# A change to a kernel

A Trainium2 kernel in raw Bass. Each change is traced through the code before it is run; then its result is given, and at the end why.

## The inputs

From the reference program:

~~~python
D_MODEL = 1024
BATCH = 1
SEQ = 256
DEPTH = 2
GRID_W = 64
CTX_LEN = 256
ROPE_BASE = 10000.0
EPS = 1e-6
N_MOD = 6
N_EVEN = (DEPTH + 1) // 2
N_ODD = DEPTH // 2
ATTN_BLK = 128
CONV_W = 4
CONV_PAD = (2, 1)
MLA_HEADS = 8
MLA_NOPE = 64
MLA_ROPE = 32
MLA_QK = MLA_NOPE + MLA_ROPE
MLA_V = 64
MLA_Q_RANK = 384
MLA_KV_RANK = 256
LRU_WIDTH = 512
LRU_BLOCKS = 8
LRU_BLOCK_DIM = LRU_WIDTH // LRU_BLOCKS
LRU_C = 8.0
AB_IN = MLA_Q_RANK + MLA_KV_RANK + MLA_ROPE + 2 * LRU_WIDTH
AB_OUT = MLA_HEADS * MLA_V + LRU_WIDTH
SWA_HEADS = 8
SWA_KV_HEADS = 2
SWA_HD = 64
WINDOW = 128
SSD_HEADS = 8
SSD_HD = 64
SSD_INNER = SSD_HEADS * SSD_HD
SSD_STATE = 128
SSD_GROUPS = 2
SSD_CHUNK = 128
SSD_CONV_DIM = SSD_INNER + 2 * SSD_GROUPS * SSD_STATE
CD_IN = SWA_HEADS * SWA_HD + 2 * SWA_KV_HEADS * SWA_HD + SSD_INNER + SSD_CONV_DIM + 2 * SSD_HEADS
CD_OUT = SWA_HEADS * SWA_HD + SSD_INNER
N_EXPERTS = 32
N_GROUPS = 4
EXPERTS_PER_GROUP = N_EXPERTS // N_GROUPS
TOP_K = 2
~~~

The reference program's inputs, by name, type and shape:

~~~text
x: float32 [1, 256, 1024]
c: float32 [1, 1024]
ctx: float32 [1, 256, 1024]
c_ctx: float32 [1024]
ada_w: float32 [2, 1024, 6144]
ada_b: float32 [2, 6144]
norm1_g: float32 [2, 1024]
norm2_g: float32 [2, 1024]
ab_w_in: float32 [1, 1024, 1696]
ab_w_out: float32 [1, 1024, 1024]
mla_q_norm_g: float32 [1, 384]
mla_w_q_up: float32 [1, 384, 768]
mla_kv_norm_g: float32 [1, 256]
mla_w_kv_up: float32 [1, 256, 1024]
mla_q_head_g: float32 [1, 96]
mla_k_head_g: float32 [1, 96]
lru_conv_w: float32 [1, 4, 512]
lru_conv_b: float32 [1, 512]
lru_w_a: float32 [1, 2, 8, 64, 64]
lru_b_a: float32 [1, 2, 512]
lru_w_x: float32 [1, 2, 8, 64, 64]
lru_b_x: float32 [1, 2, 512]
lru_lambda: float32 [1, 2, 512]
cd_w_in: float32 [1, 1024, 2320]
cd_w_out: float32 [1, 1024, 1024]
swa_q_head_g: float32 [1, 64]
swa_k_head_g: float32 [1, 64]
swa_sink: float32 [1, 8]
ssd_conv_w: float32 [1, 4, 1024]
ssd_conv_b: float32 [1, 1024]
ssd_a_log: float32 [1, 2, 8]
ssd_dt_bias: float32 [1, 2, 8]
ssd_d: float32 [1, 2, 8]
ssd_norm_g: float32 [1, 512]
router_w: float32 [1024, 32]
router_b: float32 [32]
moe_w_gate: float32 [2, 32, 1024, 512]
moe_w_up: float32 [2, 32, 1024, 512]
moe_w_down: float32 [2, 32, 512, 1024]
~~~

## The kernel

This version passes the check below. Parts that the changes do not touch are left out, as marked.

~~~python
import numpy as np
from contextlib import ExitStack
import concourse.bass as bass
from concourse import mybir
F32 = mybir.dt.float32
I32 = mybir.dt.int32
U32 = mybir.dt.uint32
ALU = mybir.AluOpType
ACT = mybir.ActivationFunctionType
AX = mybir.AxisListType
P = 128
D = 1024
KC = D // P
SEQ = 256
NT = 4
LT = SEQ // P
# ... lines 17 to 19 left out
BANK = 512
QR, KVR, RP = 384, 256, 32
NH, NOPE, QK, VD = 8, 64, 96, 64
# ... lines 23 to 27 left out
NE, NG, EPG, TOPK, DE = 32, 4, 8, 2, 512
MB = 32
MAXB = [(n * TOPK) // MB + NE for n in (2 * SEQ, SEQ)]
# ... lines 31 to 33 left out
class Chain:
    def __init__(self, engine, sem):
        self.engine, self.sem, self.n = engine, sem, 0
    def step(self, ins):
        self.n += 1
        ins.then_inc(self.sem, 1)
        self.engine.wait_ge(self.sem, self.n)
    def go(self, ins):
        self.n += 1
        ins.then_inc(self.sem, 1)
# ... lines 44 to 53 left out
class Core:
    def __init__(self, nc, ctx, ins, outs):
# ... lines 56 to 71 left out
        self.bound = sb("bound", 2 * NE + 2, I32, 1)
        self.slot = sb("slot", 2 * NT, U32)
        self.wsel = sb("wsel", 2 * NT)
        self.ps = [ctx.enter_context(nc.psum_tensor(f"bank{b}", [P, BANK], F32)) for b in range(8)]
        self.mod = nc.dram_tensor("mod", [2, 2 * NMOD * D], F32).ap()
        self.sorted_out = nc.dram_tensor("sorted_out", [(MAXB[0] + 1) * MB, D], F32).ap()
# ... lines 78 to 92 left out
    def hold_clock(self, out, n):
        width = out.shape[1] // P
        for _ in range(n):
            self.nc.tensor.matmul(out.rearrange("p (a f) -> p a f", f=P), self.ident[:],
                                  self.ident[:].unsqueeze(1).to_broadcast([P, width, P]), start=True, stop=True, skip_group_check=True)
class Modulation:
    CH = NMOD * D // BANK
    Q = P // 32
    def __init__(self, c, segments, ring, tables, condk):
        self.c, self.segments = c, segments
        self.chunks = [(layer, ch) for layer, lo, hi in segments for ch in range(lo, hi)]
# ... lines 104 to 114 left out
    def spread_columns(self, done):
        step, v = self.c.dve_chain.step, self.c.nc.vector
# ... lines 117 to 119 left out
        self.c.nc.vector.sem_inc(done, 1)
    def load_weights(self, engine, a, done):
        layer, ch = self.chunks[a]
        w = self.c.i["ada_w"].rearrange("l (p k) m -> p l k m", k=KC)[:, layer]
        engine.dma_start(self.ring[a % len(self.ring)], w[:, :, ch * BANK:(ch + 1) * BANK]).then_inc(done, 16)
    def rows_of(self, table, q, first, end):
        return table[32 * q:32 * q + 2, first * P:end * P].rearrange("s (ch n) -> s ch n", n=P)
    def load_tables(self, engine, done):
        i, Q = self.c.i, self.Q
        for q in range(Q):
            at = 0
            for layer, lo, hi in self.segments:
                src = i["ada_b"][layer].rearrange("(ch q n) -> q ch n", q=Q, n=P)[q]
                engine.dma_start(self.rows_of(self.bias, q, at, at + hi - lo), src[lo:hi].partition_broadcast(2)).then_inc(done, 16)
                at += hi - lo
            for pair in range(len(self.scales) // 2):
                layer, ch = self.chunks[self.scales[2 * pair]]
                src = i[f"norm{ch // 6 + 1}_g"][layer].rearrange("(ch q n) -> q ch n", q=Q, n=P)[q]
                engine.dma_start(self.rows_of(self.gain, q, 2 * pair, 2 * pair + 2), src.partition_broadcast(2)).then_inc(done, 16)
    def product(self, a, bank, part=0):
# ... lines 140 to 145 left out
    def finish(self, a, bank, done, part=0):
        v = self.c.nc.vector
        row = self.bias[:, a * P:(a + 1) * P]
        last = v.tensor_tensor(row, self.c.ps[bank][:, part * P:part * P + P], row, ALU.add)
# ... lines 150 to 154 left out
    def store(self, engine, done):
        for q in range(self.Q):
            at = 0
            for layer, lo, hi in self.segments:
                dst = self.c.mod[:, layer * NMOD * D:(layer + 1) * NMOD * D].rearrange("s (ch q n) -> q s ch n", q=self.Q, n=P)[q]
                engine.dma_start(dst[:, lo:hi], self.rows_of(self.bias, q, at, at + hi - lo)).then_inc(done, 16)
                at += hi - lo
def first_stage(c, md, first_chunk, other_chunks):
# ... lines 163 to 203 left out
    with nc.Block() as block:
# ... lines 205 to 237 left out
        def _(pe):
# ... lines 239 to 265 left out
            c.hold_clock(c.ps[1][:, 2 * P:4 * P], 5)
# ... lines 267 to 311 left out
def mod_row(c, stream, layer, slot, n=1):
    at = (layer * NMOD + slot) * D
# ... lines 314 to 319 left out
    nc, step = c.nc, c.dve_chain.step
# ... lines 321 to 323 left out
    nc, step = c.nc, c.dve_chain.step
# ... lines 325 to 338 left out
    nc, step = c.nc, c.dve_chain.step
# ... lines 340 to 348 left out
    nc, step = c.nc, c.dve_chain.step
# ... lines 350 to 359 left out
    nc, step = c.nc, c.dve_chain.step
# ... lines 361 to 388 left out
        self.sp = [c.scr[:, 15272 + 8 * j:15280 + 8 * j] for j in range(3)]
# ... lines 390 to 403 left out
def project_lru_stage(c, m, w_in, md, ada_in):
    nc, i = c.nc, c.i
    S = c.sem
# ... lines 407 to 422 left out
        S(x) for x in ("log_a_ready", "tanh_ready", "a_ready", "root_in_ready", "root_ready", "lru_gate_gelu"))
# ... lines 424 to 432 left out
    with nc.Block() as block:
# ... lines 434 to 451 left out
        def _(pool):
            zero_pads(c, m.xrp, 4)
            pool.sem_inc(pads, 1)
# ... lines 455 to 549 left out
        def _(dve):
            step, go, v = c.dve_chain.step, c.dve_chain.go, nc.vector
# ... lines 552 to 565 left out
            def scan(d):
# ... lines 567 to 569 left out
                if d == 0:
                    dve.sem_inc(scaled_in, 1)
                turn = slice(None, None, -1) if d else slice(None)
                for stream in (1, 0):
                    cols = slice(stream * SEQ, (stream + 1) * SEQ)
                    end = SEQ if d else 2 * SEQ - 1
                    for j in range(4):
                        go(v.tensor_tensor_scan(out[:, j, cols][:, turn], a[:, j, cols][:, turn], b[:, j, cols][:, turn],
                                                0.0 if stream else out[:, j, end:end + 1], ALU.mult, ALU.add))
# ... lines 579 to 581 left out
            dve.sem_inc(lam_e, 1)
# ... lines 583 to 586 left out
            for j in range(4):
                dve.wait_ge(out_a, j + 1)
                conv_channels(c, m.xc, m.xrp, j, [cb[:, 4 * w + j:4 * w + j + 1] for w in range(4)], cb[:, 16 + j:17 + j], 4)
                dve.sem_inc(conv_ready, 1)
# ... lines 591 to 616 left out
def mla_stage(c, m, md, ada_in, used, next_chunks):
    nc, i = c.nc, c.i
    S = c.sem
    lat_mean, lat_root, lat_norm, lat_turned, cq_t, ckv_t = (
        S(x) for x in ("latent_mean", "latent_root", "latent_normed", "latent_turned", "cq_turned_copied", "ckv_turned_copied"))
    up_squared, gains_set = S("up_squared"), S("gain_columns_set")
    up, up_out, mean_r, root_r, head_ready, head_turned, head_copied = (
        S(x) for x in ("up_product", "up_copied", "head_mean", "head_root", "head_ready", "head_turned", "head_t_copied"))
# ... lines 625 to 642 left out
    with nc.Block() as block:
# ... lines 644 to 669 left out
        def _(pe):
# ... lines 671 to 700 left out
            c.hold_clock(c.ps[0][:], 1)
# ... lines 702 to 726 left out
        def _(act):
# ... lines 728 to 756 left out
            for n in range(N):
# ... lines 758 to 765 left out
                act.sem_inc(head_copied, 1)
# ... lines 767 to 771 left out
        def _(dve):
            step, go, v = c.dve_chain.step, c.dve_chain.go, nc.vector
            v.tensor_scalar(lat, lat, 1.0 / KVR, EPS, ALU.mult, ALU.add).then_inc(lat_mean, 1)
            dve.wait_ge(small_in, 16 * 7)
            for which, g in enumerate((m.qg, m.kg)):
                halves = g[:, NOPE:].rearrange("p (a two f) -> p a two f", a=2, two=2)
                for two in range(2):
                    by_axis = halves[:, :, two, :].unsqueeze(1).to_broadcast([P, 2 * LT, 2, RP // 4])
                    go(v.tensor_tensor(m.turns[which][:, two],
# ... lines 781 to 793 left out
            for n in range(N):
# ... lines 795 to 814 left out
                dve.sem_inc(head_ready, 1)
# ... lines 816 to 826 left out
def attention_stage(c, units, q_of, k_of, v_of, scale, dst_t, p, pt, sink=None, mask=None, sp_work=None, sp_end=None, md=None, out=None, store_rows=None, ada_in=None, freed=None, norm=None):
# ... lines 828 to 842 left out
    out_after = out.after if out else {}
# ... lines 844 to 849 left out
    with nc.Block() as block:
# ... lines 851 to 883 left out
        def _(pe):
# ... lines 885 to 909 left out
            for j in range(pairs):
# ... lines 911 to 932 left out
                for u in (2 * j, 2 * j + 1):
                    if mask and j < min(out_after):
                        c.hold_clock(c.ps[7][:], 1)
# ... lines 936 to 970 left out
        def _(dve):
            step = c.dve_chain.step
            def maximum(u):
# ... lines 974 to 989 left out
                dve.sem_inc(nmax_r, 1)
# ... lines 991 to 1001 left out
            for u in range(n):
# ... lines 1003 to 1008 left out
                step(nc.vector.reciprocal(den, den))
                nc.vector.tensor_scalar(p[:, u % 4, k0 * P:T], p[:, u % 4, k0 * P:T], den, None, ALU.mult).then_inc(p_ready, 1)
                if u + 2 < n:
                    maximum(u + 2)
# ... lines 1013 to 1018 stand in the diff
                        dve.wait_ge(ada_product, a + 1)
                        md.finish(a, 7, ada_done, part)
                    if j in out_after:
                        if out_before(j) == 0:
# ... lines 1023 to 1028 left out
RING = 3
YB = 4
class Output:
    def __init__(self, c, layer, tiles, after, left, wo, halves, gates_at, tmps_at, wo_in):
        self.c, self.layer, self.wo, self.halves, self.wo_in = c, layer, wo, halves, wo_in
        self.units = [(t, q) for t in tiles for q in range(2)]
        self.after, self.left = after, left
# ... lines 1036 to 1039 left out
    def load_gates(self, engine):
        for s in self.streams:
            engine.dma_start(self.gates[s], mod_row(self.c, s, self.layer, 2)).then_inc(self.gate_in, 16)
# ... lines 1043 to 1053 left out
class MoE:
    def __init__(self, c, layer):
        self.layer = layer
        self.nt = nt = NT if layer == 0 else LT
# ... lines 1058 to 1063 left out
        self.down_in = [c.sem(f"down_in{j}") for j in range(RING)]
        self.last_gu_in, self.last_down_in = ([c.sem(f"last_{name}_{half}_in") for half in ("first", "second")] for name in ("gate_up", "down"))
        self.semaphores = [self.small_in, self.rows_in, self.gate_in, self.cols_in, *self.gu_in, *self.down_in, *self.last_gu_in, *self.last_down_in]
# ... lines 1067 to 1072 left out
        self.before = cut(c.scr, 320, 2, P)
# ... lines 1074 to 1090 left out
        self.prior, self.spare = c.scr[:, 1960:1992], c.scr[:, 1992:2024]
        self.nb_col, self.key_col, self.prior_col, self.e_col, self.place_col, self.back_col = (c.scr[:, j:j + 1] for j in range(1950, 1956))
        self.modcol = cut(c.scr, 3024 if layer else 1868, 2, 2, KC)
# ... lines 1094 to 1099 left out
        self.summed = layer == 1
        if self.summed:
# ... lines 1102 to 1112 left out
        self.pick_0, self.hit_0 = (cut(c.scr, j * nt * MB, nt, MB) for j in range(2))
# ... lines 1114 to 1120 left out
        self.spare_down = {RING + a: (place, c.sem(f"spare_down_in{a}")) for a, place in enumerate(places[:1 + layer])}
# ... lines 1122 to 1124 left out
def output_front_stage(c, m, tiles, ahead, out, sp_work):
    nc, nt = c.nc, m.nt
    S = c.sem
    product, taken = S("out_product"), S("out_added")
    means, roots, scaled, turned, ht_ready, ht_odd, h_ready = (
        S(x) for x in ("square_means", "roots_ready", "rows_scaled", "x_turned", "ht_ready", "ht_odd", "h_ready"))
# ... lines 1131 to 1137 stand in the diff
        ahead_rows, ahead_col, places = c.ps[4][:, 0:NE], c.ps[5][0:NE, 0:1], c.bank(6, 3, NE)
    streams = range(nt // LT)
    last_stream = nt // LT - 1
    ss, rest = m.sum_sq, [t for t in tiles if t >= ahead]
    W = LT * P
    left_units = [out.units[u] for u, _ in out.left]
    last_tile, first_tile, left = nt - 1, left_units[0][0], len(out.left)
    def spread(ap, n):
        return ap.unsqueeze(len(ap.shape)).to_broadcast([*ap.shape, n])
    with nc.Block() as block:
        @block.sync
        def _(sp):
            sp_work(sp)
            sp.wait_ge(product, left)
            load_matrix(c, m, sp, 1, 1, "moe_w_gate")
            if m.layer == 0:
# ... lines 1154 to 1163 stand in the diff
            pool.wait_ge(m.rows_in, 16 * len(streams))
            for t in tiles:
                g = m.rows[t // LT]
                pool.wait_ge(turned, 4 * (t // LT) + 4)
                step(nc.gpsimd.tensor_tensor(c.h[:, t, :], c.h[:, t, :], g[:, 1, :], ALU.mult))
                nc.gpsimd.tensor_tensor(c.h[:, t, :], c.h[:, t, :], g[:, 0, :], ALU.add).then_inc(h_ready, 1)
            pool.wait_ge(h_ready, nt)
        @block.scalar
        def _(act):
            def root(t):
                if t >= first_tile:
                    act.wait_ge(taken, 2 * (t - first_tile) + 2)
# ... lines 1176 to 1198 left out
        def _(pe):
# ... lines 1200 to 1221 left out
            for n, (t, q) in enumerate(left_units):
                out.product(out.left[n][0], (n + 1) % 4, out.left[n][1]).then_inc(product, 1)
                if n == (0 if last_stream else left - 1):
# ... lines 1225 to 1233 left out
            c.hold_clock(c.ps[3][:], 1 if last_stream else 2)
            turn(last_tile)
            pe.wait_ge(taken, left)
            c.hold_clock(c.ps[3][:], 1)
# ... lines 1238 to 1244 left out
            if m.summed:
                for t in tiles:
                    for half in range(2):
                        nc.tensor.matmul(m.sum_banks[t][half][:], c.ident[:], c.x[:, t, half * BANK:(half + 1) * BANK], start=True, stop=False,
                                         skip_group_check=True)
            else:
# ... lines 1251 to 1256 stand in the diff
                last = nc.tensor.matmul(rank[:, t + 1:nt + 1, :], every, m.oh[:, t:t + 1, :].to_broadcast([P, nt - t, NE]),
                                        start=False, stop=t == nt - 1)
            last.then_inc(ranked, 1)
            if m.summed:
                pe.wait_ge(weights_ready, 1)
# ... lines 1262 to 1265 left out
            spare = c.ps[1][:, 2 * P:4 * P] if m.summed else c.ps[7][:]
            c.hold_clock(spare, 1 if m.summed else 2)
            pe.wait_ge(compared, 1)
            nc.tensor.matmul(ahead_rows, m.before[0:NE, 1, :], m.ahead[0:NE, :], start=True, stop=True)
# ... lines 1270 to 1279 stand in the diff
            def scale(t):
                if t >= ahead:
                    dve.wait_ge(roots, t - ahead + 1)
                step(v.reciprocal(ss[:, t:t + 1], ss[:, t:t + 1]))
                v.tensor_scalar(c.h[:, t, :], c.x[:, t, :], ss[:, t:t + 1], None, ALU.mult).then_inc(scaled, 1)
# ... lines 1285 to 1288 left out
            go(v.memset(m.gs[:, :, :], -BIG))
            go(v.memset(m.zero, 0.0))
            go(v.memset(m.oh_and_none[:, nt, :], 0.0))
            go(v.tensor_scalar(m.steps, m.count[:, 0:nt * P // MB], float(MB), None, ALU.mult))
# ... lines 1293 to 1295 left out
            for e, key in enumerate((3.0 * BIGKEY, -2.0 * BIGKEY, 2.0 * BIGKEY, -BIGKEY, BIGKEY)[0:RING + len(m.spare_down)]):
                go(v.memset(m.prior[:, e:e + 1], key))
            wait()
            for row, col in ((m.prior, m.prior_col), (m.count, m.e_col)):
                step(v.tensor_tensor(m.spare[0:NE, :], row[0:NE, :], c.ident[0:NE, 0:NE], ALU.mult))
                step(v.tensor_reduce(col[0:NE], m.spare[0:NE, :], AX.X, ALU.add))
            if m.summed:
# ... lines 1303 to 1305 left out
            def add(n):
                dve.wait_ge(product, n + 1)
                if n:
                    dve.wait_ge(taken, n)
                out.add(out.left[n][0], (n + 1) % 4, out.tmps[1]).then_inc(taken, 1)
# ... lines 1311 to 1327 left out
            for t in range(nt):
                for g in range(NG):
                    go(v.max(m.top[:, t, g, :], m.bi[:, t, g * EPG:(g + 1) * EPG]))
            wait()
            step(v.tensor_tensor(m.gs[:, 0:nt, 0:NG], m.top[:, 0:nt, :, 0], m.top[:, 0:nt, :, 1], ALU.add))
            for t in range(nt):
                go(v.max(m.best[:, t, :], m.gs[:, t, :]))
            wait()
            for t in range(nt):
                go(v.max_index(m.which[:, t, :], m.best[:, t, :], m.gs[:, t, :]))
# ... lines 1338 to 1344 left out
            for t in range(nt):
                go(v.max(m.best[:, t, :], m.bi[:, t, :]))
            wait()
            for t in range(nt):
                go(v.max_index(m.which[:, t, :], m.best[:, t, :], m.bi[:, t, :]))
# ... lines 1350 to 1360 left out
            dve.sem_inc(weights_ready, 1)
# ... lines 1362 to 1366 left out
            go(v.scalar_tensor_tensor(m.key, m.nb, float(MB), m.prior, ALU.mult, ALU.add))
            step(v.tensor_tensor(m.spare[0:NE, :], m.nb[0:NE, :], c.ident[0:NE, 0:NE], ALU.mult))
            step(v.tensor_reduce(m.nb_col[0:NE], m.spare[0:NE, :], AX.X, ALU.add))
# ... lines 1370 to 1372 left out
            v.tensor_tensor(m.pick_0, m.hit_0, m.oh[:, 0:nt, 0:1].to_broadcast([P, nt, MB]), ALU.mult).then_inc(picked, 1)
            dve.wait_ge(load_ranks, 1)
            for place, back, at in ((m.place_col[0:NE], m.back_col[0:NE], ahead_col),
                                    (m.place[0:NE, :], m.back[0:NE, :], ahead_rows[0:NE, :])):
                step(v.tensor_scalar(back, at, -2.0, 2.0 * NE - 1.0, ALU.mult, ALU.add))
                go(v.scalar_tensor_tensor(place, at, 2.0, back, ALU.mult, ALU.min))
            wait()
# ... lines 1380 to 1394 stand in the diff
        dst, src, done = m.down[j], c.i[name].rearrange("l e (p k) n -> l p e (k n)", k=DE // P), m.down_in[j]
    else:
        dst, src, done = m.gu[j][:, int(name == "moe_w_up")], c.i[name].rearrange("l e (p k) n -> l p e (k n)", k=KC), m.gu_in[j]
    sp.dma_start(dst.rearrange("p k n -> p (k n)"), src[m.layer][:, at, :].rearrange("p e n -> p (e n)")).then_inc(done, 16)
def load_half(c, m, sp, e, j, name, half, done):
    at = slice(e, e + 1) if isinstance(e, int) else bass.ds(e, 1)
    dst, k = (m.down[j], DE // P) if name == "moe_w_down" else (m.gu[j][:, int(name == "moe_w_up")], KC)
    n = dst.shape[2]
    src = c.i[name].rearrange("l e (p k) n -> l p e (k n)", k=k)[m.layer][:, at, half * k // 2 * n:(half + 1) * k // 2 * n]
    sp.dma_start(dst[:, half * k // 2:(half + 1) * k // 2, :].rearrange("p k n -> p (k n)"), src.rearrange("p e n -> p (e n)")).then_inc(done, 16)
def load_gate_up_half(c, m, sp, e, j, half, done):
    load_half(c, m, sp, e, j, "moe_w_gate", half, done)
    load_half(c, m, sp, e, j, "moe_w_up", half, done)
def load_spare_down(c, m, sp, e):
    src = c.i["moe_w_down"].rearrange("l e (p k) n -> l e p (k n)", k=DE // P)[m.layer, e]
# ... lines 1410 to 1417 left out
def load_gate_up(c, m, sp, e, j):
    load_matrix(c, m, sp, e, j, "moe_w_gate")
    load_matrix(c, m, sp, e, j, "moe_w_up")
def load_expert(c, m, sp, e, j):
    load_gate_up(c, m, sp, e, j)
    load_matrix(c, m, sp, e, j, "moe_w_down")
def load_rows(c, m, sp):
    for s in range(m.nt // LT):
        sp.dma_start(m.rows[s].rearrange("p a b -> p (a b)"), mod_row(c, s, m.layer, 3, 2)).then_inc(m.rows_in, 16)
def load_tables(c, m, sp):
    at = (m.layer * NMOD + 3) * D
# ... lines 1429 to 1431 left out
    if m.summed:
        for q in range(CB):
            at = (m.layer * NMOD + 5) * D + q * (D // CB)
# ... lines 1435 to 1440 left out
def gather_rows(c, m, pick, tiles):
    DQ = D // CB
    for t in tiles:
        for q in range(CB):
            last = c.nc.tensor.matmul(c.ps[0][MB * q:MB * q + MB, 0:DQ], pick[:, t, :], c.h[:, t, q * DQ:(q + 1) * DQ],
                                      start=t == 0, stop=t == m.nt - 1)
    return last
def turn_gathered(c, m):
    return c.nc.vector.transpose(m.xt, c.bank(0, MB, KC).rearrange("p j k -> p k j"))
def slots_of_rows(c, m):
    step, v, nt = c.dve_chain.step, c.nc.vector, m.nt
# ... lines 1452 to 1455 left out
    if m.summed:
# ... lines 1457 to 1459 left out
def experts_stage(c, m, used=()):
    nc, nt = c.nc, m.nt
    S = c.sem
    gathered, xt_ready, gu_first, gu_product, silu_r, hm_ready, hmt_ready, y_product, y_copied = (
        S(x) for x in ("rows_gathered", "rows_turned", "gate_up_first_half", "gate_up_product", "silu_ready", "hidden_ready", "hidden_turned",
                       "down_product", "block_out_copied"))
    rest_stored = S("last_blocks_stored")
    y_stored = [S(f"block_out_stored{j}") for j in range(YB)]
    hits, picked, moved_on = S("slot_hits"), S("rows_picked"), S("slots_moved_on")
    all_stored, released, slots_known = S("all_blocks_stored"), S("slot_part_free"), S("slots_known")
    last_block = MAXB[m.layer]
    FQ, DQ = DE // CB, D // CB
    ROUNDS = NE // RING
    def bound(engine, e, low, high):
        at = slice(e, e + 1) if isinstance(e, int) else bass.ds(e, 1)
        return engine.value_load(c.bound[0:1, at], min_val=low, max_val=high)
    def total(engine):
        return bound(engine, NE, NE, last_block)
    with nc.Block() as block:
        @block.sync
        def _(sp):
            spare = range(RING, RING + len(m.spare_down))
            def refill(place, j):
                end = bound(sp, place - (RING - 1), 1, last_block)
                e = place if isinstance(place, int) and place in spare else bound(sp, place + (NE + 2), 0, NE - 1)
                if isinstance(place, int) and place == RING:
                    for half in range(2):
                        sp.wait_ge((gu_first, gu_product)[half], end)
                        sp.sem_inc(released, 1)
                        load_gate_up_half(c, m, sp, e, j, half, m.gu_in[j])
                    return
                sp.wait_ge(gu_product, end)
                sp.sem_inc(released, 1)
# ... lines 1493 to 1497 left out
            def refill_down(place, j):
                end = bound(sp, place - (RING - 1), 1, last_block)
                e = bound(sp, place + (NE + 2), 0, NE - 1)
                sp.wait_ge(y_product, end)
                sp.sem_inc(released, 1)
                if isinstance(place, int) and place == NE - 1:
                    for half in range(2):
                        load_half(c, m, sp, e, j, "moe_w_down", half, m.last_down_in[half])
                else:
                    load_matrix(c, m, sp, e, j, "moe_w_down")
            for place in range(RING, 2 * RING):
                refill(place, place - RING)
                if place not in spare:
# ... lines 1511 to 1522 left out
        @block.tensor
        def _(pe):
            def gather():
                gather_rows(c, m, m.pick, range(nt)).then_inc(gathered, 1)
# ... lines 1527 to 1540 stand in the diff
                with pe.Fori(first, end) as b:
                    pe.wait_ge(xt_ready, b + 1)
                    if place_last:
                        pe.wait_ge(picked, b + 2)
                        gather()
                    for half in range(2):
# ... lines 1547 to 1552 left out
                        if place_0 and half == 0:
                            last.then_inc(gu_first, 1)
                    last.then_inc(gu_product, 1)
                    if not place_last:
                        pe.wait_ge(picked, b + 2)
# ... lines 1558 to 1560 left out
                    for half in range(2):
                        if down_waits[half]:
                            pe.wait_ge(*down_waits[half])
                        for k in range(half * DE // P // 2, (half + 1) * DE // P // 2):
                            for q in range(CB):
# ... lines 1566 to 1571 stand in the diff
                for j in range(RING):
                    expert(r * RING + j, j, r)
            for e in range(ROUNDS * RING, NE):
                expert(e, e % RING, e // RING)
        @block.scalar
        def _(act):
            act.sem_inc(y_copied, 1)
            act.wait_ge(slots_known, 1)
            but_one = bound(act, NE + 1, NE - 1, last_block - 1)
# ... lines 1581 to 1592 left out
            for j in range(YB):
                act.sem_inc(y_stored[j], 16)
            with act.Fori(0, quads) as r:
                for j in range(YB):
                    block_out(r * YB + j, j, y_stored[j], r * 16 + 16)
                act.sem_inc(rest_stored, 16 * YB)
            act.sem_inc(rest_stored, 16)
# ... lines 1600 to 1605 left out
            act.sem_inc(all_stored, 1)
        @block.vector
        def _(dve):
            v = nc.vector
            def begin_picks():
                dve.sem_inc(gathered, 1)
                dve.sem_inc(hits, 1)
                dve.sem_inc(picked, 1)
                v.tensor_scalar(m.cur, m.cur, float(-MB), None, ALU.add).then_inc(moved_on, 1)
                dve.wait_ge(moved_on, 1)
            def pick(n):
# ... lines 1617 to 1619 left out
                v.tensor_tensor(m.pick, m.hit[:, 0], m.hit[:, 1], ALU.add).then_inc(picked, 1)
                v.tensor_scalar(m.cur, m.cur, float(-MB), None, ALU.add).then_inc(moved_on, 1)
                dve.wait_ge(moved_on, n + 1)
            def turn_rows():
                turn_gathered(c, m).then_inc(xt_ready, 1)
            dve.sem_inc(xt_ready, 1)
            slots_of_rows(c, m)
            dve.sem_inc(slots_known, 1)
            begin_picks()
            pick(1)
            with dve.Fori(0, total(dve)) as b:
# ... lines 1631 to 1634 left out
                dve.wait_ge(gathered, b + 2)
                turn_rows()
                pick(b + 2)
def experts_sum_stage(c, m, out):
    nc, nt = c.nc, m.nt
    S = c.sem
    gathered, xt_ready, gu_first, gu_product, silu_r, hm_ready, hmt_ready, y_product = (
        S(x) for x in ("rows_gathered", "rows_turned", "gate_up_first_half", "gate_up_product", "silu_ready", "hidden_ready", "hidden_turned", "down_product"))
    hits, picked, moved_on, released = S("slot_hits"), S("rows_picked"), S("slots_moved_on"), S("slot_part_free")
# ... lines 1644 to 1647 left out
    last_block = MAXB[m.layer]
    FQ, DQ = DE // CB, D // CB
    ROUNDS = NE // RING
    def bound(engine, e, low, high):
        at = slice(e, e + 1) if isinstance(e, int) else bass.ds(e, 1)
        return engine.value_load(c.bound[0:1, at], min_val=low, max_val=high)
    def total(engine):
        return bound(engine, NE, NE, last_block)
    with nc.Block() as block:
        @block.sync
        def _(sp):
            spare = range(RING, RING + len(m.spare_down))
            def refill(place, j):
                end = bound(sp, place - (RING - 1), 1, last_block)
                e = place if isinstance(place, int) and place in spare else bound(sp, place + (NE + 2), 0, NE - 1)
                if isinstance(place, int) and place == RING:
                    for half in range(2):
                        sp.wait_ge((gu_first, gu_product)[half], end)
                        sp.sem_inc(released, 1)
                        load_gate_up_half(c, m, sp, e, j, half, m.gu_in[j])
                    return
                sp.wait_ge(gu_product, end)
                sp.sem_inc(released, 1)
# ... lines 1671 to 1675 left out
            def refill_down(place, before, j):
                end = bound(sp, before + 1, 1, last_block)
                e = bound(sp, place + (NE + 2), 0, NE - 1)
                sp.wait_ge(y_product, end)
                sp.sem_inc(released, 1)
                if isinstance(place, int) and place == NE - 1:
                    for half in range(2):
                        load_half(c, m, sp, e, j, "moe_w_down", half, m.last_down_in[half])
                else:
                    load_matrix(c, m, sp, e, j, "moe_w_down")
            for place in range(RING, 2 * RING):
                refill(place, place - RING)
                refill_down(place + RING if place in spare else place, place - RING, place - RING)
            for place in range(2 * RING, 3 * RING):
                refill(place, place - 2 * RING)
                if place - RING not in spare:
# ... lines 1692 to 1704 left out
        def _(pe):
            def gather():
                gather_rows(c, m, m.pick, range(nt)).then_inc(gathered, 1)
# ... lines 1708 to 1722 left out
                        t = (q + turn) % 2
                        last = nc.tensor.matmul(m.sum_banks[t][q // 2][:, q % 2 * DQ:(q % 2 + 1) * DQ], m.spread[MB * q:MB * q + MB, t * P:(t + 1) * P],
                                                m.gated[MB * q:MB * q + MB, :], start=False, stop=stop and turn == 1, skip_group_check=True)
                    last.then_inc(added if turn else half_added, 1)
# ... lines 1727 to 1740 stand in the diff
                with pe.Fori(first, end) as b:
                    pe.wait_ge(xt_ready, b + 1)
                    if place_last:
                        add_block(b + 1, False)
                        pe.wait_ge(picked, b + 2)
                        gather()
                    for half in range(2):
# ... lines 1748 to 1753 left out
                        if place_0 and half == 0:
                            last.then_inc(gu_first, 1)
                    last.then_inc(gu_product, 1)
                    if not place_last:
                        add_block(b + 1, False, place_0)
                        pe.wait_ge(picked, b + 2)
                        gather()
                    pe.wait_ge(hmt_ready, b + 1)
                    for half in range(2):
                        if down_waits[half]:
                            pe.wait_ge(*down_waits[half])
                        for k in range(half * DE // P // 2, (half + 1) * DE // P // 2):
                            for q in range(CB):
# ... lines 1767 to 1772 stand in the diff
                for j in range(RING):
                    expert(r * RING + j, j, r)
            for e in range(ROUNDS * RING, NE):
                expert(e, e % RING, e // RING)
# ... lines 1777 to 1789 left out
        def _(dve):
            v = nc.vector
            W = nt * P
            def begin_picks():
                dve.sem_inc(gathered, 1)
                dve.sem_inc(hits, 1)
                dve.sem_inc(picked, 1)
                v.tensor_scalar(m.cur, m.cur, float(-MB), None, ALU.add).then_inc(moved_on, 1)
                dve.wait_ge(moved_on, 1)
            def pick(n):
# ... lines 1800 to 1802 left out
                v.tensor_tensor(m.pick, m.hit[:, 0], m.hit[:, 1], ALU.add).then_inc(picked, 1)
                v.tensor_scalar(m.cur, m.cur, float(-MB), None, ALU.add).then_inc(moved_on, 1)
                dve.wait_ge(moved_on, n + 1)
            def turn_rows():
                turn_gathered(c, m).then_inc(xt_ready, 1)
# ... lines 1808 to 1813 left out
            dve.sem_inc(xt_ready, 1)
            slots_of_rows(c, m)
            dve.sem_inc(slots_known, 1)
# ... lines 1817 to 1823 left out
            dve.sem_inc(gated, 1)
            n = total(dve)
            with dve.Fori(0, n) as b:
# ... lines 1827 to 1830 left out
                dve.wait_ge(gathered, b + 2)
# ... lines 1832 to 1869 left out
        self.sp = [cut(c.scr, o + 128 + 64 * j, NT, 2 * SH) for j in range(3)]
# ... lines 1871 to 1890 left out
def combine_project_ssd_stage(c, mo, m, prefetch, w_in, load_wo, used):
    nc, i = c.nc, c.i
    S = c.sem
# ... lines 1894 to 1899 left out
    gate_in, gathered, weighed, added = S("moe_gate_in"), [S(f"rows_gathered{t}") for t in tiles], S("first_rows_weighed"), S("rows_added")
    cols_in, eps_set, means, roots, scaled, turned, act_evicted, dve_evicted = (
        S(x) for x in ("mod_columns_in", "eps_set", "square_means", "roots_ready", "rows_scaled", "x_turned", "ht_even", "ht_odd"))
# ... lines 1903 to 1908 left out
        S(x) for x in ("xs_turned", "xs_copied", "cumulated", "cb_product", "cb_masked", "row_broadcast", "exponent_ready", "decay_ready",
                       "mixer_ready", "pair_done", "y_done"))
# ... lines 1911 to 1914 left out
        S(x) for x in ("head_mean", "head_root", "head_ready", "head_turned", "head_t_copied", "queries_copied"))
# ... lines 1916 to 1946 left out
    with nc.Block() as block:
        @block.sync
        def _(sp):
            for s in streams:
                sp.dma_start(mo.gate[:, s, :], mod_row(c, s, mo.layer, 5)).then_inc(gate_in, 16)
            row = (mo.layer + 1) * NMOD * D
            for s in streams:
                sp.dma_start(modcol[:, s], c.mod[s, row:row + 2 * D].rearrange("(a p k) -> p a k", a=2, k=KC)).then_inc(cols_in, 16)
            for t in tiles:
                sp.wait_ge(gathered[t], 32)
# ... lines 1957 to 1974 left out
        def _(pool):
            for t in tiles:
                for k in range(TOPK):
                    pool.indirect_dma_start(mo.pair[:, t, k, :], None, c.sorted_out,
                                            bass.IndirectOffsetOnAxis(ap=c.slot[:, k * NT + t:k * NT + t + 1], axis=0)
                                            ).then_inc(gathered[t], 16)
            pool.wait_ge(added, LT)
            zero_pads(c, m.xbp, 8)
            pool.sem_inc(pads, 1)
# ... lines 1984 to 1987 left out
        def _(pe):
# ... lines 1989 to 2072 left out
            c.hold_clock(c.ps[0][:], 5)
            turn_x(0)
            c.hold_clock(c.ps[0][:], 2)
# ... lines 2076 to 2130 left out
            c.hold_clock(c.ps[0][:], 5)
        @block.scalar
        def _(act):
# ... lines 2134 to 2145 left out
            def weigh(t):
                act.wait_ge(gathered[t], 32)
# ... lines 2148 to 2220 left out
        def _(dve):
            step, go, v = c.dve_chain.step, c.dve_chain.go, nc.vector
# ... lines 2223 to 2267 left out
            dve.sem_inc(dt_e, 1)
# ... lines 2269 to 2273 left out
            dve.sem_inc(a_ready, 1)
# ... lines 2275 to 2277 left out
            go(v.tensor_copy(m.d_col[0:HD, :], pairs[0:HD, 0, :]))
            go(v.tensor_copy(m.d_col[HD:P, :], pairs[HD:P, 1, :]))
# ... lines 2280 to 2295 left out
            def norm_keys():
# ... lines 2297 to 2304 left out
                dve.sem_inc(head_ready, 1)
# ... lines 2306 to 2308 left out
            def turn_queries(t):
                turn_pairs(q_rows[:, t * NH:(t + 1) * NH], t, NH)
                dve.sem_inc(head_ready, 1)
            between = (square_queries, None, norm_keys, scale_queries, lambda: turn_queries(0), lambda: turn_queries(1), None, None)
            square_keys()
            for j in range(8):
                dve.wait_ge(out_a, j + 1)
                conv_channels(c, m.u, m.xbp, j, [c.cols_cd[:, 8 * w + j:8 * w + j + 1] for w in range(4)], c.cols_cd[:, 32 + j:33 + j], 4, wide(j))
                dve.sem_inc(conv_r, 1)
                if between[j]:
                    between[j]()
            def mask_grams(g):
                dve.wait_ge(gram, g + 1)
                b = 1 + 2 * g
                for d in range(2):
                    go(v.tensor_tensor(m.cb[:, d, g, 0:LT, :], c.bank(b, 2, SEQ), m.tri[:, 2 * d:2 * d + 2, :], ALU.mult))
                    go(v.tensor_copy(m.cb[:, d, g, LT:, :], c.bank(b + 1, 2, SEQ)))
                c.dve_chain.wait()
                dve.sem_inc(gram_out, 1)
# ... lines 2328 to 2333 left out
            for d in range(2):
                for s in range(NT):
                    go(v.tensor_tensor(m.xdt[:, d, s, :].rearrange("p (h f) -> p h f", h=SH), m.xs[:, s, :].rearrange("p (h f) -> p h f", h=SH),
# ... lines 2337 to 2367 left out
            for j in range(4):
                go(v.scalar_tensor_tensor(m.y_t[:, j, :], m.y[:, j, :], c.cols_cd[:, 40 + j:41 + j], m.root, ALU.mult, ALU.mult))
            c.dve_chain.wait()
def program(nc, ins, outs):
    with ExitStack() as ctx:
        c = Core(nc, ctx, ins, outs)
        first = Modulation(c, [(0, 0, 4)], [(c.scr, j * KC * BANK) for j in range(3)] + [(c.ring[0], KC * BANK)],
# ... lines 2375 to 2377 left out
        last = Modulation(c, [(1, 2, Modulation.CH)], [(c.ring[0], j * KC * BANK) for j in (0, 2, 1)],
                          c.ring[1][:, 8192:9984], c.ring[1][:, 9984:10240])
# ... lines 2380 to 2388 left out
        first_stage(c, first, first_chunk, other_chunks)
# ... lines 2390 to 2397 left out
        after = {NH // 2 * (u // 2 + 1) + 2 + u % 2: (u, range(KC)) for u in range(2 * (NT - 1))}
        out = Output(c, 0, everyone, after, [(u, range(KC)) for u in range(2 * (NT - 1), 2 * NT)], m.wo, (m.attn_t, m.gr), 9120, (1344, 3072), wo_in)
# ... lines 2400 to 2403 left out
        def first_weights(sp):
            load_rows(c, mo, sp)
            load_matrix(c, mo, sp, 1, 1, "moe_w_down")
# ... lines 2407 to 2418 left out
        combine_project_ssd_stage(c, done_moe, m, first_chunks, w_in, load_wo, c.done_semaphores([*w_in, wo_in, *mo.semaphores]))
        def loads(sp):
            load_expert(c, mo, sp, 0, 0)
            load_matrix(c, mo, sp, 1, 1, "moe_w_down")
# ... lines 2423 to 2429 stand in the diff
            return slice(h % 2 * HD, (h % 2 + 1) * HD)
        attention_stage(c, units, lambda h, t: m.qt[half_of(h), h // 2, t * P:(t + 1) * P], lambda h: m.kt[half_of(h), h // (NH // KVH), :],
                        lambda h, k: m.kv[:, k, KVH * HD + h // (NH // KVH) * HD:KVH * HD + (h // (NH // KVH) + 1) * HD],
                        HD ** -0.5, m.attn_t, m.p, m.pt, sink=m.sink, mask=lambda t: (1 - t, m.far[:, t, :]), sp_work=loads, out=out,
                        freed=(4, lambda sp: load_matrix(c, mo, sp, 1, 1, "moe_w_up")),
                        norm=(mo, [(0, 6)], lambda t: c.ht_flat[:, 3072:3072 + D], len(units) - 1))
        def first_weights(sp):
            load_rows(c, mo, sp)
            load_matrix(c, mo, sp, 2, 2, "moe_w_up")
        output_front_stage(c, mo, range(LT), 1, out, first_weights)
        experts_sum_stage(c, mo, outs["out"])
INPUTS = ["x", "c", "ctx", "c_ctx", "ada_w", "ada_b", "norm1_g", "norm2_g", "ab_w_in", "ab_w_out", "mla_q_norm_g",
# ... lines 2442 to 2444 left out
          "router_w", "router_b", "moe_w_gate", "moe_w_up", "moe_w_down"]
# ... lines 2446 to 2466 left out
def kernel(**inputs):
# ... lines 2468 to 2472 left out
    ins = {k[3:]: nc.dram_tensor(k, v.shape, mybir.dt.from_np(v.dtype), kind="ExternalInput").ap() for k, v in arrays.items()}
# ... lines 2474 to 2476 left out
~~~

## The check

Each version is built for the chip and then run in the instruction-level simulator with its race detector on. The run must end, and the outputs must be finite and agree with the reference within bounds. A version can fail by a data race, a semaphore race, a deadlock, NaN or inf, wrong values, a read of memory that it has not written, or a refusal by the build. The simulator fills memory that was never written with NaN and refuses most reads of bytes that still belong to an earlier tile.

## Change 1, to the kernel above

~~~diff
--- before.py
+++ after.py
@@ -1013,6 +1013,7 @@
                 j = u // 2
                 if u % 2 and j:
                     copy_out(j - 1)
+                if u % 2:
                     for part, a in enumerate(ada_after.get(j, ())):
                         if a == 0:
                             dve.wait_ge(tables_in, 16 * md.n_loads)
@@ -1131,7 +1132,8 @@
     part_logits, part_copied, logits, scored, chosen, ranked, stacked = (
         S(x) for x in ("part_logits", "part_copied", "router_logits", "router_scores", "experts_chosen", "ranks", "ident_stacked"))
     compared, load_ranks, placed, sums_ready = (S(x) for x in ("loads_compared", "load_ranks", "experts_placed", "places_summed"))
-    weights_ready, picked, gathered = S("row_weights_ready"), S("first_rows_picked"), S("first_rows_gathered")
+    weights_ready, picked, gathered, bounds_out = (S(x) for x in ("row_weights_ready", "first_rows_picked", "first_rows_gathered", "bounds_written"))
+    early = nt - nt // 4
     if m.summed:
         ahead_rows, ahead_col, places = c.ps[1][:, P:P + NE], c.ps[1][0:NE, P + 64:P + 65], c.bank(1, 3, NE)
     else:
@@ -1154,10 +1156,14 @@
                 load_matrix(c, m, sp, 1, 1, "moe_w_up")
                 sp.wait_ge(taken, left)
                 load_gate_up(c, m, sp, 2, 2)
-            sp.wait_ge(h_ready, nt)
-            load_matrix(c, m, sp, 2, 2, "moe_w_down")
+                sp.wait_ge(h_ready, LT)
+            else:
+                sp.wait_ge(taken, left)
+            load_half(c, m, sp, 2, 2, "moe_w_down", 0, m.down_in[2])
             sp.wait_ge(part_logits, len(streams))
             load_spare_down(c, m, sp, RING)
+            sp.wait_ge(h_ready, nt)
+            load_half(c, m, sp, 2, 2, "moe_w_down", 1, m.down_in[2])
         @block.gpsimd
         def _(pool):
             step = c.pool_chain.step
@@ -1251,6 +1257,7 @@
                 pe.wait_ge(scored, 1)
                 c.hold_clock(c.ps[7][:], 6)
             rank, prior, every = c.bank(2, 16, NE), m.before[:, 0, :], m.before[:, 1, :]
+            c.hold_clock(c.ps[0][:] if m.summed else c.ps[7][:], 4)
             pe.wait_ge(chosen, 1)
             nc.tensor.matmul(rank[:, 0:nt + 1, :], prior, m.oh_and_none, start=True, stop=False)
             for t in range(nt):
@@ -1270,10 +1277,17 @@
             nc.tensor.matmul(ahead_col, m.ahead[0:NE, :], m.before[0:NE, 1, 0:1], start=True, stop=True).then_inc(load_ranks, 1)
             pe.wait_ge(h_ready, nt)
             pe.wait_ge(picked, 1)
-            gather_rows(c, m, m.pick_0, range(nt // 2))
+            last = gather_rows(c, m, m.pick_0, range(early))
+            if early == nt:
+                last.then_inc(gathered, 1)
             pe.wait_ge(placed, 1)
             nc.tensor.matmul(places, m.before[0:NE, 1, :], m.sums[0:NE, :, :], start=True, stop=True).then_inc(sums_ready, 1)
-            gather_rows(c, m, m.pick_0, range(nt // 2, nt)).then_inc(gathered, 1)
+            if early < nt:
+                gather_rows(c, m, m.pick_0, range(early, nt)).then_inc(gathered, 1)
+            if early < nt:
+                c.hold_clock(spare, 1)
+            pe.wait_ge(bounds_out, 1)
+            m.first_end = pe.value_load(c.bound[0:1, 1:2], min_val=1, max_val=MAXB[m.layer])
         @block.vector
         def _(dve):
             step, go, wait, v = c.dve_chain.step, c.dve_chain.go, c.dve_chain.wait, nc.vector
@@ -1380,15 +1394,20 @@
             go(v.tensor_scalar(m.sums[0:NE, 0, :], m.place[0:NE, :], m.place_col[0:NE], m.nb_col[0:NE], ALU.is_gt, ALU.mult))
             go(v.tensor_scalar(m.sums[0:NE, 1, :], m.count[0:NE, :], m.place_col[0:NE], m.nb_col[0:NE], ALU.is_ge, ALU.mult))
             v.tensor_scalar(m.sums[0:NE, 2, :], m.count[0:NE, :], m.place_col[0:NE], m.e_col[0:NE], ALU.is_equal, ALU.mult).then_inc(placed, 1)
+            if early == nt:
+                dve.wait_ge(gathered, 1)
+                go(turn_gathered(c, m))
             dve.wait_ge(sums_ready, 1)
             go(v.tensor_copy(m.nb, places[:, 0, :]))
             go(v.tensor_copy(c.bound[0:1, 0:1], m.zero[0:1, 0:1]))
             go(v.tensor_copy(c.bound[0:1, 1:NE + 1], places[0:1, 1, :]))
             go(v.tensor_scalar(c.bound[0:1, NE + 1:NE + 2], places[0:1, 1, NE - 1:NE], -1.0, None, ALU.add))
             go(v.tensor_copy(c.bound[0:1, NE + 2:2 * NE + 2], places[0:1, 2, :]))
-            dve.wait_ge(gathered, 1)
-            go(turn_gathered(c, m))
             wait()
+            dve.sem_inc(bounds_out, 1)
+            if early < nt:
+                dve.wait_ge(gathered, 1)
+                step(turn_gathered(c, m))
 def load_matrix(c, m, sp, e, j, name):
     at = slice(e, e + 1) if isinstance(e, int) else bass.ds(e, 1)
     if name == "moe_w_down":
@@ -1527,14 +1546,14 @@
             def expert(e, j, rounds):
                 down, down_in = [m.down[j][:, k, :] for k in range(DE // P)], m.down_in[j]
                 if isinstance(rounds, int) and rounds == 0 or RING + j not in m.spare_down:
-                    down_loads = rounds * 16 + 16
+                    down_loads = rounds * 16 + (32 if j == 2 else 16)
                 elif isinstance(e, int) and e == RING + j:
                     (down, down_in), down_loads = m.spare_down[e], 32
                 else:
                     down_loads = rounds * 16
-                first = bound(pe, e, 0, last_block - 1)
-                end = bound(pe, e + 1, 1, last_block)
                 place_0, place_last = (isinstance(e, int) and e == at for at in (0, NE - 1))
+                first = 0 if place_0 else bound(pe, e, 0, last_block - 1)
+                end = m.first_end if place_0 else bound(pe, e + 1, 1, last_block)
                 gu_loads = rounds * 32 + 32 if j or isinstance(rounds, int) and rounds == 0 else rounds * 32 + 64
                 gu_waits = [(w, 32) for w in m.last_gu_in] if place_last else [(m.gu_in[j], gu_loads), None]
                 down_waits = [(w, 16) for w in m.last_down_in] if place_last else [(down_in, down_loads), None]
@@ -1566,6 +1585,7 @@
                                 last = nc.tensor.matmul(c.ps[3][MB * q:MB * q + MB, 0:DQ], m.hmt[:, k, :], down[k][:, q * DQ:(q + 1) * DQ],
                                                         start=k == 0, stop=k == DE // P - 1)
                     last.then_inc(y_product, 1)
+            c.hold_clock(c.ps[0][:], 2)
             for place in range(2 * RING):
                 expert(place, place % RING, place // RING)
             with pe.Fori(2, ROUNDS) as r:
@@ -1727,14 +1747,14 @@
             def expert(e, j, rounds):
                 down, down_in = [m.down[j][:, k, :] for k in range(DE // P)], m.down_in[j]
                 if isinstance(rounds, int) and rounds == 0 or RING + j not in m.spare_down:
-                    down_loads = rounds * 16 + 16
+                    down_loads = rounds * 16 + (32 if j == 2 else 16)
                 elif isinstance(e, int) and e == RING + j:
                     (down, down_in), down_loads = m.spare_down[e], 32
                 else:
                     down_loads = rounds * 16
-                first = bound(pe, e, 0, last_block - 1)
-                end = bound(pe, e + 1, 1, last_block)
                 place_0, place_last = (isinstance(e, int) and e == at for at in (0, NE - 1))
+                first = 0 if place_0 else bound(pe, e, 0, last_block - 1)
+                end = m.first_end if place_0 else bound(pe, e + 1, 1, last_block)
                 gu_loads = rounds * 32 + 32 if j or isinstance(rounds, int) and rounds == 0 else rounds * 32 + 64
                 gu_waits = [(w, 32) for w in m.last_gu_in] if place_last else [(m.gu_in[j], gu_loads), None]
                 down_waits = [(w, 16) for w in m.last_down_in] if place_last else [(down_in, down_loads), None]
@@ -1767,6 +1787,7 @@
                                 last = nc.tensor.matmul(c.ps[3][MB * q:MB * q + MB, 0:DQ], m.hmt[:, k, :], down[k][:, q * DQ:(q + 1) * DQ],
                                                         start=k == 0, stop=k == DE // P - 1)
                     last.then_inc(y_product, 1)
+            c.hold_clock(c.ps[0][:], 2)
             for place in range(2 * RING):
                 expert(place, place % RING, place // RING)
             with pe.Fori(2, ROUNDS) as r:
@@ -2423,7 +2444,7 @@
             load_matrix(c, mo, sp, 2, 2, "moe_w_gate")
             load_spare_down(c, mo, sp, RING + 1)
         attn_half, scan_half = range(4), range(4, KC)
-        after = {1: (2, scan_half), 2: (3, scan_half), 3: (0, scan_half), 4: (1, scan_half), 5: (0, attn_half), 6: (1, attn_half)}
+        after = {0: (2, scan_half), 1: (3, scan_half), 2: (0, scan_half), 3: (1, scan_half), 5: (0, attn_half), 6: (1, attn_half)}
         out = Output(c, 1, range(LT), after, [(2, attn_half), (3, attn_half)], m.wo, (m.attn_t, m.y_t), 11456, (12480, 12480), wo_in)
         units = [(h, t, 0) for t in range(LT) for h in range(NH)]
         def half_of(h):
~~~

### Trace

1. The diff, in order:
   - Attention DVE: the `ada_after` and `out_after` block moves from `if u % 2 and j` to `if u % 2`, so it also runs for pair 0.
   - Front stage names: new semaphore `bounds_out`, and `early = nt - nt // 4`.
   - Front SP: down matrix 2 becomes two `load_half` calls on `m.down_in[2]`, with `load_spare_down` between them.
   - Front PE: four `hold_clock` matmuls before `chosen` (bank 0 when summed, bank 7 otherwise), a new gather split, another hold, and a `value_load` of `c.bound[0:1, 1:2]`.
   - Front DVE: `turn_gathered` moves, and `bounds_out` is raised.
   - Both expert stages: `down_loads` adds 32 for j=2, place 0 uses `0` and `m.first_end`, and two holds go to bank 0.
   - Layer 1 `after`: scan halves move from pairs 1..4 to 0..3.

2. Does the count on `down_in[2]` agree with its loads? `load_half` does one DMA with `then_inc(done, 16)`, so the first fill gives 16+16=32. Place 2 (rounds 0) waits for 0+32. Place 5 (rounds 1) waits for 48 = 32 plus one `load_matrix`. Place 29 (rounds 9) waits for 176 = 32 + 9*16. Each wait equals the sum of all loads issued so far, so no partial completion of a later DMA can meet it; the next refill comes only after `y_product`. The Trainium skill's DMA page says only the full sum means landed, and the full sum is what is used.

3. Could j=2 fall into the spare branches? `places[:1 + layer]` gives keys {3} or {3, 4}; RING+2=5 is in neither. Place 31 has 31%3=1 and uses `last_down_in`. The j=2 branch is always the first one, so the count holds.

4. Do the halves cover the matrix? `DE // P`=4 and n=1024. Half 0 takes k 0..1, source columns 0..2047; half 1 takes k 2..3, columns 2048..4095. `at` is slice(2, 3). Shapes agree on both sides.

5. Does the earlier half 0 overwrite live bytes? Layer 0 waits for `h_ready` at 2, so the pool's reads of `m.rows[0]` have finished if tiles run upward. `m.rows[1]` is still live until 4. Half 1 waits for `h_ready` at nt. Each rows pair is 2*1024 elements, the size of one half, which suits this staging. Layer 1 waits for `taken` at 2, after the last left adds, and half 1 again waits for `h_ready` at 2. The placements of `m.rows`, `m.down[2]` and the spare place are left out. The spare load no longer follows `h_ready` at nt; the last wait before it is `part_logits`. No overlap can be shown from the printed lines.

6. Gather split. Layer 0: early=4-1=3, so t=0..2, then `places`, then t=3 with stop true. Layer 1: early=2-0=2, so t=0 starts and t=1 stops, and `gathered` is raised there. The open group is in bank 0 and `places` is in bank 6 or bank 1, so no start flag in the open bank falls between. `gathered` is raised exactly once in either layer.

7. Is there a cycle? Layer 1: DVE raises `picked`, then `placed`, then waits for `gathered`. PE needs `h_ready` and `picked` for that, then meets `placed`, then raises `sums_ready`; DVE copies, waits on its chain and raises `bounds_out`, for which PE waits. Layer 0: PE meets `placed`, raises `sums_ready` and `gathered`, holds bank 7 and waits for `bounds_out`; DVE raises it before waiting for `gathered`. No ring forms.

8. Bank sharing in that stretch. Layer 1 DVE reads bank 0 in `turn_gathered` while PE writes `places` in bank 1; after that PE does only the load. Layer 0 PE holds bank 7 while DVE reads bank 6 and bank 0. Different banks, so the collision rule of the Trainium skill's PSUM page is kept.

9. `m.xt` is now written in layer 1 while PE may read `m.before` and `m.sums`. `m.before` is at 320 in scratch; the place of `m.xt` is left out. It is an open spot, without printed evidence of overlap.

10. Who writes `c.bound[0:1, 1:2]` before PE loads it? `go(v.tensor_copy(c.bound[0:1, 1:NE + 1], ...))`, then `wait()`, then `dve.sem_inc(bounds_out, 1)`. `wait()` drains the chain, so the inc is not a dispatch-only signal. Bounds 1 and MAXB match the former `bound(pe, 1, 1, last_block)`. `c.bound[0]` is zero by the copy of `m.zero`, so `first = 0` is equal. `m.first_end` is set per MoE object on the same engine before its expert stage is traced.

11. New holds. Before `chosen`, layer 0 uses bank 7, already held after `scored`. Layer 1 uses bank 0: the left products use banks (n+1)%4 = 1 and 2, rank is bank 2, ahead and places are bank 1. Logits and turn banks are left out, so a reader of bank 0 cannot be ruled out by print alone. The later gather starts with t==0 and clears its quadrants, so stale identity values do not enter. In the expert stages the hold is PE's first new work on bank 0. Its old reader `turn_gathered` ended in the front stage under `wait()` or `step`, and the first new gather follows on the same PE queue. The stage's first turn waits for `gathered` at b+2=2, a gather issued after the hold.

12. Attention, pair 0 in layer 1: at u=1 DVE has issued p for u=1 and `maximum(3)`, skips `copy_out(-1)`, then reaches the add for `after[0]`. `out_before(0)` is 0, so the first-use wait moves with it. On PE, `j < min(out_after)` becomes j<0, so bank 7 holds vanish and the first product takes bank 7. Operands are `m.y_t` from the preceding stage and `m.wo` under `wo_in`. The PE product lines are left out; if they were skipped for j=0 DVE would hang, but nothing printed shows this.

13. Do the other maps change? Layer 0 `after` begins at 4*1+2=6. The contents of `ada_after` are left out; a key 0 there would previously have left its chunk unfinished. In layer 1 the units run 2, 3, 0, 1 in scan halves, then 0, 1 at pairs 5 and 6, and 2, 3 remain left. The norm entry (0, 6) still follows tile 0's last add, and `freed=(4, ...)` comes no earlier than four outputs or four pairs, whichever its left-out wait counts.

14. Weighing: counts, shapes, loop bounds and the wait order close. The riskiest access is the early half 0 load over possible rows, for which `sp.wait_ge(h_ready, LT)` and the retained `sp.wait_ge(h_ready, nt)` before half 1 are the closing lines. Next is the layer 1 hold in bank 0. A data race through a left-out placement is the chief remaining danger; the forecast is that the check is passed.

Verdict before the run: it passes the check (chance of passing: 75 in 100).

### Result

The version passed the check.

## Why change 1 passed

A near version failed with a data race:

~~~text
PsumBankConflict: PSUM bank conflict (core 0): DVE READ(bank1) and the earlier PE WRITE(bank1) both use PSUM bank 1, partitions 0-31, and nothing orders them: the earlier instruction is PE instruction #5258 and engine DVE is only synchronized with PE instructions through #5257.
Prior Instruction I-7514 :  PE Matmult out=[dt.float32@bank1_set+256:[[512, 128], [1, 256]]] in=[dt.float32@sb_ident_set:[[128, 128], [0, 2], [1, 128]], dt.float32@sb_ident_set:[[128, 128], [1, 128]]] start_tensor_calc=True stop_tensor_calc=True tile_size=(128, 128) tile_position=(0, 0) 
[cut]
~~~

From that version to this one:

~~~diff
--- before.py
+++ after.py
@@ -1285,5 +1285,6 @@
             if early < nt:
                 gather_rows(c, m, m.pick_0, range(early, nt)).then_inc(gathered, 1)
-            c.hold_clock(spare, 1)
+            if early < nt:
+                c.hold_clock(spare, 1)
             pe.wait_ge(bounds_out, 1)
             m.first_end = pe.value_load(c.bound[0:1, 1:2], min_val=1, max_val=MAXB[m.layer])
~~~

The easiest place to break is the end of the front stage in layer 1. There `nt` is 2, `early = nt - nt // 4` is 2, and both `places` and `spare` lie in bank 1. PE writes `places`, raises `sums_ready`, and DVE then issues five operations, of which four read `places` (three copies and one `tensor_scalar`) and one copies `m.zero`. Until `bounds_out`, nothing holds PE back from DVE.

The near version ran `c.hold_clock(spare, 1)` there unconditionally. Its message shows a PE Matmult writing `bank1_set+256`, 256 columns wide, which is `c.ps[1][:, 2 * P:4 * P]`, against a DVE read of bank 1. DVE is synchronized only through the preceding PE instruction, #5257; that this is the `places` matmul, and the reader a `places` copy, is likely. Disjoint columns do not help: the Trainium skill's PSUM page makes bank and quadrant the unit of collision, and the message agrees.

`if early < nt:` removes that hold in layer 1. PE goes straight to `pe.wait_ge(bounds_out, 1)`, raised after `wait()`. In layer 0 `early` is 3, so the hold runs, but on bank 7 while DVE reads banks 6 and 0.

The trace in hindsight. Step 8 decided it: in layer 1, after `places`, "PE does only the load". It did not name the guard `if early < nt:` or the bank 1 hold it suppresses, and step 14 ranked the half load and the bank 0 hold as riskier.

The recounts agree: 32, 48 and 176 in step 2, and the split at 3 and 2 in step 6.

Steps 5, 9 and 11 left buffer placements or bank 0 readers open. Steps 12 and 13 rested on left-out lines for the product's bank, `out_before`, `ada_after`, the norm entry and `freed`. The pass shows no reported fault from these in the simulated program; timings on a chip are not run.

To carry over. When a clock-holding matmul is added after a semaphore that releases another engine's PSUM reads, check for each layer whether its bank is the one being read, even at disjoint columns, and which wait or guard keeps them apart.
